# Weight staging ring rebuilt as three index-addressed tiles, with paired conversions and reshuffled small buffers

A Trainium2 kernel in Tile, reviewed for correctness before it was run.

## The reference

~~~python
import math
import jax, jax.numpy as jnp
from jax import lax
import numpy as np
D_MODEL = 2048
BATCH = 1
SEQ = 256
DEPTH = 2
N_A_LAYERS = DEPTH // 2
N_B_LAYERS = DEPTH - N_A_LAYERS
GLA_HEADS = 4
GLA_DK = D_MODEL // 2
GLA_DV = D_MODEL
GLA_HK = GLA_DK // GLA_HEADS
GLA_HV = GLA_DV // GLA_HEADS
GATE_RANK = 16
GATE_TAU = 16.0
GLA_CHUNK = 64
GLA_IN = 2 * GLA_DK + 2 * GLA_DV + GATE_RANK
DIFF_HEADS = 8
DIFF_HD = D_MODEL // DIFF_HEADS // 2
Q_BLOCK = 128
LAMBDA_INIT_STD = 0.1
REL_BUCKETS = 32
REL_MAX_EXACT = REL_BUCKETS // 2
REL_MAX_DIST = 128
D_FF = ((8 * D_MODEL // 3 + 255) // 256) * 256
EPS = 1e-6
kernel_name = "yoco_gla_diffattn_hybrid"
def rmsnorm(x, g):
    xf = x.astype(jnp.float32)
    y = xf * lax.rsqrt(jnp.mean(xf * xf, axis=-1, keepdims=True) + EPS)
    return (y * g.astype(jnp.float32)).astype(x.dtype)
def swiglu(h, w_gate_up, w_down):
    gate, up = jnp.split(h @ w_gate_up, 2, axis=-1)
    return (jax.nn.silu(gate) * up) @ w_down
def _to_chunks(t, n_heads, head_dim):
    b, s, _ = t.shape
    return t.reshape(b, s // GLA_CHUNK, GLA_CHUNK, n_heads, head_dim).transpose(0, 3, 1, 2, 4)
def gla_mixer(h, w_in, w_fgate, b_fgate, g_norm, w_out):
    b, s, _ = h.shape
    f32 = jnp.float32
    proj = h @ w_in
    q, k, v, r, g_lr = jnp.split(
        proj, [GLA_DK, 2 * GLA_DK, 2 * GLA_DK + GLA_DV, 2 * GLA_DK + 2 * GLA_DV], axis=-1)
    log_a = jax.nn.log_sigmoid((g_lr @ w_fgate + b_fgate).astype(f32)) / GATE_TAU
    q = _to_chunks(q.astype(f32), GLA_HEADS, GLA_HK) * (GLA_HK ** -0.5)
    k = _to_chunks(k.astype(f32), GLA_HEADS, GLA_HK)
    v = _to_chunks(v.astype(f32), GLA_HEADS, GLA_HV)
    bcum = jnp.cumsum(_to_chunks(log_a, GLA_HEADS, GLA_HK), axis=-2)
    b_last = bcum[..., -1:, :]
    q_dec = q * jnp.exp(bcum)
    k_inv = k * jnp.exp(-bcum)
    k_end = k * jnp.exp(b_last - bcum)
    causal = jnp.tril(jnp.ones((GLA_CHUNK, GLA_CHUNK), dtype=bool))
    att = jnp.where(causal, jnp.einsum('bhncd,bhnjd->bhncj', q_dec, k_inv), 0.0)
    o_intra = jnp.einsum('bhncj,bhnje->bhnce', att, v)
    def step(state, xs):
        qd, ke, vc, dec = xs
        o = jnp.einsum('bhcd,bhde->bhce', qd, state)
        state = dec[..., None] * state + jnp.einsum('bhcd,bhce->bhde', ke, vc)
        return state, o
    xs = (jnp.moveaxis(q_dec, 2, 0), jnp.moveaxis(k_end, 2, 0), jnp.moveaxis(v, 2, 0),
          jnp.moveaxis(jnp.exp(b_last[..., 0, :]), 2, 0))
    state0 = jnp.zeros((b, GLA_HEADS, GLA_HK, GLA_HV), f32)
    _, o_inter = lax.scan(step, state0, xs)
    o = o_intra + jnp.moveaxis(o_inter, 0, 2)
    o = o.transpose(0, 2, 3, 1, 4).reshape(b, s, GLA_HEADS, GLA_HV)
    gate = jax.nn.silu(r.astype(f32)).reshape(b, s, GLA_HEADS, GLA_HV)
    o = rmsnorm(o, g_norm) * gate
    return o.reshape(b, s, GLA_DV).astype(h.dtype) @ w_out
def t5_bucket(dist):
    n = jnp.maximum(dist, 0)
    nf = jnp.maximum(n, 1).astype(jnp.float32)
    large = REL_MAX_EXACT + (jnp.log(nf / REL_MAX_EXACT) / math.log(REL_MAX_DIST / REL_MAX_EXACT)
                             * (REL_BUCKETS - REL_MAX_EXACT)).astype(jnp.int32)
    large = jnp.minimum(large, REL_BUCKETS - 1)
    return jnp.where(n < REL_MAX_EXACT, n, large)
def shared_kv(x, kv_norm_g, w_kv):
    b, s, _ = x.shape
    k, v = jnp.split(rmsnorm(x, kv_norm_g) @ w_kv, 2, axis=-1)
    k = k.astype(jnp.float32).reshape(b, s, DIFF_HEADS, 2, DIFF_HD).transpose(0, 2, 3, 1, 4)
    v = v.astype(jnp.float32).reshape(b, s, DIFF_HEADS, 2 * DIFF_HD).transpose(0, 2, 1, 3)
    return k, v
def diff_mixer(h, k_sh, v_sh, rel_bias_table, w_q, lam_q1, lam_k1, lam_q2, lam_k2,
               subln_g, w_out, lambda_init):
    b, s, _ = h.shape
    f32 = jnp.float32
    q = (h @ w_q).astype(f32).reshape(b, s, DIFF_HEADS, 2, DIFF_HD) * (DIFF_HD ** -0.5)
    n_blk = s // Q_BLOCK
    q_blocks = q.reshape(b, n_blk, Q_BLOCK, DIFF_HEADS, 2, DIFF_HD).transpose(1, 0, 3, 4, 2, 5)
    lam = (jnp.exp(jnp.sum(lam_q1.astype(f32) * lam_k1.astype(f32)))
           - jnp.exp(jnp.sum(lam_q2.astype(f32) * lam_k2.astype(f32))) + lambda_init)
    table = rel_bias_table.astype(f32)
    k_pos = jnp.arange(s)
    def attend(args):
        qb, start = args
        scores = jnp.einsum('bhmqd,bhmkd->bhmqk', qb, k_sh)
        dist = (start + jnp.arange(Q_BLOCK))[:, None] - k_pos[None, :]
        bias = jnp.take(table, t5_bucket(dist), axis=0)
        scores = scores + jnp.transpose(bias, (2, 0, 1))[None, :, None]
        scores = jnp.where(dist >= 0, scores, -jnp.inf)
        p = jax.nn.softmax(scores, axis=-1)
        a = p[:, :, 0] - lam * p[:, :, 1]
        return jnp.einsum('bhqk,bhke->bhqe', a, v_sh)
    o = lax.map(attend, (q_blocks, jnp.arange(n_blk) * Q_BLOCK))
    o = o.transpose(1, 0, 3, 2, 4).reshape(b, s, DIFF_HEADS, 2 * DIFF_HD)
    o = rmsnorm(o, subln_g) * (1.0 - lambda_init)
    return o.reshape(b, s, D_MODEL).astype(h.dtype) @ w_out
def setup_inputs(seed: int = 0) -> dict:
    key = jax.random.key(seed)
    ks = jax.random.split(key, 24)
    f32 = jnp.float32
    def nrm(k, shape, scale):
        return jax.random.normal(k, shape, f32) * scale
    def gain(k, shape):
        return 1.0 + 0.05 * jax.random.normal(k, shape, f32)
    return {
        "x": nrm(ks[0], (BATCH, SEQ, D_MODEL), 1.0),
        "rel_bias_table": nrm(ks[1], (REL_BUCKETS, DIFF_HEADS), 0.5),
        "kv_norm_g": gain(ks[2], (D_MODEL,)),
        "w_kv": nrm(ks[3], (D_MODEL, 2 * D_MODEL), D_MODEL ** -0.5),
        "gla_w_in": nrm(ks[4], (N_A_LAYERS, D_MODEL, GLA_IN), D_MODEL ** -0.5),
        "gla_w_fgate": nrm(ks[5], (N_A_LAYERS, GATE_RANK, GLA_DK), GATE_RANK ** -0.5),
        "gla_b_fgate": nrm(ks[6], (N_A_LAYERS, GLA_DK), 0.1),
        "gla_norm_g": gain(ks[7], (N_A_LAYERS, GLA_HV)),
        "gla_w_out": nrm(ks[8], (N_A_LAYERS, GLA_DV, D_MODEL), GLA_DV ** -0.5),
        "diff_w_q": nrm(ks[9], (N_B_LAYERS, D_MODEL, D_MODEL), D_MODEL ** -0.5),
        "diff_lam_q1": nrm(ks[10], (N_B_LAYERS, DIFF_HD), LAMBDA_INIT_STD),
        "diff_lam_k1": nrm(ks[11], (N_B_LAYERS, DIFF_HD), LAMBDA_INIT_STD),
        "diff_lam_q2": nrm(ks[12], (N_B_LAYERS, DIFF_HD), LAMBDA_INIT_STD),
        "diff_lam_k2": nrm(ks[13], (N_B_LAYERS, DIFF_HD), LAMBDA_INIT_STD),
        "diff_subln_g": gain(ks[14], (N_B_LAYERS, 2 * DIFF_HD)),
        "diff_w_out": nrm(ks[15], (N_B_LAYERS, D_MODEL, D_MODEL), D_MODEL ** -0.5),
        "pre_mix_g": gain(ks[16], (DEPTH, D_MODEL)),
        "post_mix_g": gain(ks[17], (DEPTH, D_MODEL)),
        "pre_ffn_g": gain(ks[18], (DEPTH, D_MODEL)),
        "post_ffn_g": gain(ks[19], (DEPTH, D_MODEL)),
        "ffn_w_gate_up": nrm(ks[20], (DEPTH, D_MODEL, 2 * D_FF), D_MODEL ** -0.5),
        "ffn_w_down": nrm(ks[21], (DEPTH, D_FF, D_MODEL), D_FF ** -0.5),
    }
def reference(x, rel_bias_table, kv_norm_g, w_kv, gla_w_in, gla_w_fgate, gla_b_fgate,
              gla_norm_g, gla_w_out, diff_w_q, diff_lam_q1, diff_lam_k1, diff_lam_q2,
              diff_lam_k2, diff_subln_g, diff_w_out, pre_mix_g, post_mix_g, pre_ffn_g,
              post_ffn_g, ffn_w_gate_up, ffn_w_down):
    k_sh = None
    v_sh = None
    for i in range(DEPTH):
        h = rmsnorm(x, pre_mix_g[i])
        if i < N_A_LAYERS:
            mix = gla_mixer(h, gla_w_in[i], gla_w_fgate[i], gla_b_fgate[i],
                            gla_norm_g[i], gla_w_out[i])
        else:
            if i == N_A_LAYERS:
                k_sh, v_sh = shared_kv(x, kv_norm_g, w_kv)
            j = i - N_A_LAYERS
            lambda_init = 0.8 - 0.6 * math.exp(-0.3 * i)
            mix = diff_mixer(h, k_sh, v_sh, rel_bias_table, diff_w_q[j], diff_lam_q1[j],
                             diff_lam_k1[j], diff_lam_q2[j], diff_lam_k2[j], diff_subln_g[j],
                             diff_w_out[j], lambda_init)
        x = x + rmsnorm(mix, post_mix_g[i])
        f = swiglu(rmsnorm(x, pre_ffn_g[i]), ffn_w_gate_up[i], ffn_w_down[i])
        x = x + rmsnorm(f, post_ffn_g[i])
    return x
_drawn_inputs = setup_inputs
def setup_inputs(seed=0):
    import zlib
    import numpy as np
    out = dict(_drawn_inputs(seed))
    spreads = {}
    factors = {}
    for name, (base, spread) in spreads.items():
        noise = np.random.default_rng([zlib.crc32(name.encode()), seed]).standard_normal(out[name].shape)
        drawn = base * np.exp(spread * noise) if base else spread * noise
        out[name] = __import__('jax').numpy.asarray(drawn.astype(out[name].dtype))
    for name, factor in factors.items():
        out[name] = (out[name] * factor).astype(out[name].dtype)
    return out
~~~

## The kernel before

This version passed the check below.

Parts that the change does not touch are left out, as marked.

~~~python
import math
from contextlib import ExitStack
import numpy as np
import concourse.bass as bass
import concourse.tile as tile
from concourse import mybir
from concourse._compat import with_exitstack
from concourse.masks import make_identity
F32 = mybir.dt.float32
F32R = mybir.dt.float32r
U8 = mybir.dt.uint8
AF = mybir.ActivationFunctionType
ALU = mybir.AluOpType
AX = mybir.AxisListType
P = 128
D = 2048
SEQ = 256
KT = D // P
C = 512
D_FF = 5632
GLA_HEADS = 4
GLA_DK = 1024
GATE_RANK = 16
RANKS = 3 * GATE_RANK
GATE_TAU = 16.0
CHUNK = 64
DIFF_HEADS = 8
DIFF_HD = 128
REL_BUCKETS = 32
REL_MAX_EXACT = 16
REL_MAX_DIST = 128
EPS = 1e-6
NEG = -1.0e30
LAMBDA_INIT = 0.8 - 0.6 * math.exp(-0.3 * 1)
FF_GROUPS = ((0, 1), (2, 3), (4, 5), (6, 7), (8,), (9, 10))
FAST_MIX = (0, 2, 4, 6)
FAST_FFN = (0, 2, 3, 4, 6)
FAST_SECOND = (0, 2, 4, 6)
FAST_OUT = (0, 2, 3, 5)
FAST_V = (0, 2, 4, 5)
SKEW, LAST_SKEW = 7, 8
CHAIN = (3, 4, 5, 6)
FIRST_X = {1: [(1, 0), (0, 1)], 3: [(1, 1)], 5: [(0, 2)], 7: [(1, 2)], 9: [(0, 3)], 11: [(1, 3)]}
NRAW, NRING = 5, 9
V_BEGIN, V_EVERY, V_Q = 16, 3, 1
def ffn_pairs(c):
    return FAST_SECOND if c == 1 else FAST_FFN
def ffn_steps():
    steps, waiting = [], []
    for grp in FF_GROUPS:
        for n, c in enumerate(grp):
            steps.append(("up", c))
            if waiting and (n or len(grp) > 1):
                steps.append(waiting.pop(0))
        if len(grp) == 1:
            steps.append(waiting.pop(0))
            waiting.append(("down", grp, (0, 1, 2, 3)))
        else:
            steps.append(("down", grp, (0, 1)))
            waiting.append(("down", grp, (2, 3)))
    return steps + waiting
def down_order(grp, chunks):
    if len(grp) == 2 and chunks == (0, 1):
        return [(c, half + s) for half in (0, 2) for c in chunks for s in range(2)]
    return [(c, s) for c in chunks for s in range(2 * len(grp))]
def weight_stream():
    out = []
    def chunk(name, n, ns=8, s0=0):
        out.extend((name, (n, s0 + s), "plain") for s in range(ns))
    def block(name, n):
        out.extend((name, (n, s), "plain") for s in range(2))
    def duo(c1, c2, fast):
        for s in range(8):
            if s in fast:
                out.extend(("duo", (c1, c2, s), kind) for kind in ("a", "b", "c", "d"))
            else:
                out.extend((name, (n, s), "plain") for name, n in (c1, c2))
    def ffn(i):
        for kind, which, *chunks in ffn_steps():
            if kind == "down":
                out.extend((f"w_d{i}", (c, 2 * which[0] + s), "plain") for c, s in down_order(which, *chunks))
# ... lines 82 to 109 left out
    return out
def load_list(stream):
    out = []
    for name, idx, kind in stream:
# ... lines 114 to 118 left out
class Split:
# ... lines 120 to 124 left out
    def hi(self, kt, sl=slice(None)):
        return self.part(kt, 1, sl, 0)[:, 0, :]
    def lo(self, kt, sl=slice(None)):
        return self.part(kt, 1, sl, 1)[:, 0, :]
    def tokens(self, kt, b):
        sl = slice(b * P, (b + 1) * P)
        return self.hi(kt, sl), self.lo(kt, sl)
    def both(self, kt):
        return self.tiles[kt // 8][:, kt % 8, :, :].rearrange("p w t -> p (w t)")
class Forms:
    def __init__(self, pairs, always, tile):
        self.pairs, self.tiles, self.d = pairs, [tile], None
        self.plain = [k for k in range(KT) if k // 2 not in always]
    def all(self, i, p):
        return self.tiles[i // 4][:, i % 4, p, :, :]
    def fast(self, i, which):
        return tuple(self.all(i, p)[:, which, :] for p in range(2))
    def diff(self, kt):
        return tuple(self.d[:, self.plain.index(kt), p, :] for p in range(2))
class Trunk:
    def __init__(self, ctx, tc, t):
        self.ctx, self.tc, self.nc, self.t = ctx, tc, tc.nc, t
        def pool(name, **kw):
            return ctx.enter_context(tc.tile_pool(name=name, bufs=1, **kw))
        self.const = pool("const")
        self.big = pool("big")
        self.ring = pool("ring")
        self.hs = pool("hs")
        self.psum = pool("psum", space=bass.MemoryType.PSUM)
        self.dram = pool("dram", space=bass.MemoryType.DRAM)
        self.n = 0
        self.later = []
        self.stream = weight_stream()
        self.loads = load_list(self.stream)
        self.n_used = self.n_done = 0
        self.subs = {}
        self.raws = {}
        self.n_dma = self.n_conv = self.n_take = self.n_free = 0
        self.pool_lo = set()
        self.n_narrow = 0
        self.cap = 2
        self.ident = self.const.tile([P, P], F32, tag="ident", name="ident")
    def uid(self, s):
        self.n += 1
        return f"{s}_{self.n}"
    def acc(self):
        return self.psum.tile([P, C], F32, tag="acc", name=self.uid("acc"), bufs=6)
    def tp(self):
        return self.psum.tile([P, 4, P], F32, tag="tp", name=self.uid("tp"), bufs=2)
    def scratch(self):
        return self.hs.tile([P, C], F32, tag="hs", name=self.uid("hs"), bufs=3)
    def stat(self, w=4):
        return self.const.tile([P, w], F32, tag=f"stat{w}", name=self.uid("st"), bufs=8)
    def keep(self, name, w=1):
        return self.const.tile([P, w], F32, tag=name, name=name)
    def whole(self, i, shape, name, dt=F32):
        return self.big.tile(shape, dt, tag=f"big{i}", name=name)
# ... lines 182 to 187 left out
        return run
    def defer(self, ticks, fn):
        self.later.append([ticks, fn])
    def tick(self):
        for e in self.later:
            e[0] -= 1
        due = [e for e in self.later if e[0] <= 0]
        self.later = [e for e in self.later if e[0] > 0]
        for e in due:
            e[1]()
    def load(self):
        name, idx = self.loads[self.n_dma]
        raw = self.ring.tile([P, 1024], F32, tag="raw", name=self.uid("raw"), bufs=NRAW)
        self.nc.sync.dma_start(raw, self.t[name][idx])
        self.raws[self.n_dma] = raw
        self.n_dma += 1
    def raw(self):
        if self.n_dma == self.n_used:
            self.load()
        self.n_used += 1
        return self.raws.pop(self.n_used - 1)
    def places(self, w):
        if w == 1024:
            return [self.ring.tile([P, w], F32R, tag=n, name=self.uid(n), bufs=NRING) for n in ("hi", "lo")]
        pool, bufs, rooms = self.narrow
        turn = self.n_narrow % (bufs + rooms)
        self.n_narrow += 1
        if turn >= bufs:
            return self.room[turn - bufs]
        return [pool.tile([P, w], F32R, tag=n + "5", name=self.uid(n), bufs=bufs) for n in ("hi", "lo")]
    def split_halves(self, src):
        nc = self.nc
        hi, lo = self.places(2 * C)
        for j in range(2):
            sl = slice(j * C, (j + 1) * C)
            nc.vector.tensor_copy(hi[:, sl], src[:, sl])
            nc.vector.tensor_tensor(out=lo[:, sl], in0=src[:, sl], in1=hi[:, sl].bitcast(F32), op=ALU.subtract)
        return hi, lo
    def split(self, src, gp=False):
        nc = self.nc
        w = src.shape[-1]
        hi, lo = self.places(w)
        nc.scalar.copy(hi, src)
        eng = nc.gpsimd if gp else nc.vector
        eng.tensor_tensor(out=lo, in0=src, in1=hi.bitcast(F32), op=ALU.subtract)
        return hi, lo
    def split_beside(self, src):
        hi = self.places(1024)[0]
        self.nc.scalar.copy(hi, src)
        h, v = (a[:, : KT * RANKS].rearrange("p (k r) -> p k r", k=KT) for a in (hi, src))
        self.nc.vector.tensor_tensor(
            out=h[:, :, 2 * GATE_RANK :], in0=v[:, :, 2 * GATE_RANK :], in1=h[:, :, :GATE_RANK].bitcast(F32),
            op=ALU.subtract,
        )
        return hi
    def sums(self):
        nc = self.nc
        r1, r2 = self.pending
        t2 = self.narrow[0].tile([P, C], F32, tag="sum", name=self.uid("sum"))
        def add(out, in0, in1):
            nc.vector.tensor_tensor(out=out, in0=in0, in1=in1, op=ALU.add)
        add(r1[:, :C], r1[:, :C], r2[:, :C])
        add(r2[:, :C], r2[:, :C], r2[:, C:])
        add(t2, r1[:, :C], r2[:, C:])
        add(r1[:, C:], t2, r1[:, C:])
        self.pending = r1, r2, t2
    def convert(self):
        n = self.n_conv
        kind = self.stream[n][2]
        self.n_done += kind in ("plain", "beside", "c", "b")
        if kind == "plain":
            self.subs[n] = self.split(self.raw(), n in self.pool_lo) if n else self.split_halves(self.raw())
        elif kind == "beside":
            self.subs[n] = self.split_beside(self.raw())
        elif kind == "a":
            self.pending = self.raw(), self.raw()
            self.subs[n] = self.split(self.pending[0])
        else:
            if kind == "b":
                self.sums()
            self.subs[n] = self.split(self.pending["cbd".index(kind)])
        self.n_conv += 1
    def pump(self):
        n = len(self.stream)
        while self.n_conv < min(n, self.n_free + NRING, self.n_take + self.cap):
            self.convert()
            while self.n_dma < min(len(self.loads), self.n_done + NRAW):
                self.load()
    def take(self, name, idx, kind="plain"):
        n = self.n_take
        assert self.stream[n] == (name, idx, kind), (self.stream[n], name, idx, kind)
        self.n_take += 1
        self.pump()
        return self.subs.pop(n)
    def free(self):
        self.n_free += 1
        self.cap += self.n_free >= 8
        self.pump()
    def mm_act(self, ps, aT, b, s, wp, ns):
        nc = self.nc
        whi, wlo = wp
        for j in range(2):
            kt = 2 * s + j
            ah = aT.hi(kt, slice(b * P, (b + 1) * P))
            al = aT.lo(kt, slice(b * P, (b + 1) * P))
            rh = whi[:, j * C : (j + 1) * C]
            rl = wlo[:, j * C : (j + 1) * C]
# ... lines 295 to 297 left out
    def chunk_act(self, aT, w, n, ns, evac, s0=0, head=0, tail=0, hook=None):
        ps = [self.acc(), self.acc()]
        subs = {}
        for s in range(head):
            subs[s] = self.take(w, (n, s0 + s))
            self.mm_act(ps[0], aT, 0, s, subs[s], ns)
            if hook:
                hook(s, 0)
# ... lines 306 to 400 left out
    def duo_apart(self, aT, forms, fast, chunks, early, late):
# ... lines 402 to 407 left out
        for s in range(8):
            k1, k2 = 2 * s, 2 * s + 1
            if s not in fast:
                for (w, n), banks in zip(chunks, ((1, 3), (2, 7))):
                    wp = self.take(w, (n, s))
                    for b, bank in enumerate(banks):
                        for j in range(2):
                            add(bank, aT.tokens(k1 + j, b), wp, j, s == 7 and j == 1)
                        if b:
                            self.free()
# ... lines 418 to 420 left out
                continue
            f, last = forms.pairs.index(s), s == fast[-1]
            plan = {
                "a": ((0, aT.tokens(k1, 0)), (1, aT.tokens(k2, 0))),
# ... lines 425 to 427 left out
            }
            for kind, prods in plan.items():
                wp = self.take("duo", (*chunks, s), kind)
                for j, (bank, a) in enumerate(prods):
                    add(bank, a, wp, j, last and bank in (0, 4, 5, 6))
                self.free()
                if kind != "d":
                    self.tick()
            if last:
                early(ps)
    def rest_of(self, forms, i, name):
        rest = self.whole(i, [P, KT, 2, P], name, F32R)
        m = 4 * max(len(forms.pairs) - 4, 0)
        if m:
            forms.tiles.append(rest[:, :m, :, :].rearrange("p (f w) h t -> p f h w t", w=4))
        n = m + len(forms.plain)
        forms.d = rest[:, m:n, :, :]
        rooms = self.narrow[2]
        room = rest[:, n : n + 4 * rooms, :, :].rearrange("p (r w) h t -> p r (w h t)", w=2)
        self.room = [(room[:, 2 * i, :], room[:, 2 * i + 1, :]) for i in range(rooms)]
    def build_forms(self, aT, forms, rooms):
        nc = self.nc
        def op(out, in0, in1, how):
            nc.vector.tensor_tensor(out=out, in0=in0, in1=in1, op=how)
        def split(dst, src):
            hi, lo = dst
            nc.scalar.copy(hi, src)
            op(lo, src, hi.bitcast(F32), ALU.subtract)
        def fast_step(i):
            k1, temp = 2 * forms.pairs[i], rooms[i]
            hi, lo = (aT.part(k1, 2, slice(None), p).bitcast(F32) for p in range(2))
            r = temp[0].rearrange("p (k t) -> p k t", k=2)
            v = temp[1].rearrange("p (w t) -> p w t", w=4)
            op(r, hi, lo, ALU.add)
            a11, a21, a12, a22 = (r[:, k, b * P : (b + 1) * P] for k in range(2) for b in range(2))
            op(v[:, 2, :], a11, a21, ALU.subtract)
            op(v[:, 0, :], a21, a22, ALU.subtract)
            op(v[:, 1, :], v[:, 2, :], a22, ALU.add)
            op(v[:, 3, :], a12, v[:, 1, :], ALU.subtract)
            split(tuple(forms.all(i, p) for p in range(2)), v)
        def diff_step(k, n):
            at = forms.plain.index(k)
            u, v = (temp[: , : n * P].rearrange("p (k t) -> p k t", k=n) for temp in rooms[-1])
            for out, p in ((u, 0), (v, 1)):
                a, b = (aT.part(k, n, slice(h * P, (h + 1) * P), p).bitcast(F32) for h in range(2))
                op(out, a, b, ALU.subtract)
            op(u, u, v, ALU.add)
            split(tuple(forms.d[:, at : at + n, p, :] for p in range(2)), u)
        fasts = [lambda i=i: fast_step(i) for i in range(len(forms.pairs))]
        diffs = [lambda s=s: diff_step(2 * s, 2) for s in range(8) if 2 * s in forms.plain]
        return fasts, diffs
    def block_w(self, aT, w, n, evac):
# ... lines 480 to 495 left out
    def summed(self, out, p=P):
# ... lines 497 to 500 left out
        return evac
    def split_T(self, dst, kt0, src, b):
        nc = self.nc
        tp = self.tp()
# ... lines 505 to 525 left out
    def square(self, src, acc):
        junk = self.hs.tile([P, C], F32, tag="junk", name=self.uid("junk"), bufs=1)
        self.nc.scalar.activation(junk[:, : src.shape[-1]], src, AF.Square, accum_out=acc)
    def gain(self, vec, c):
        g = self.hs.tile([P, C], F32, tag="gain", name=self.uid("gain"), bufs=2)
        self.nc.sync.dma_start(g, vec[:, c * C : (c + 1) * C].partition_broadcast(P))
        return g
    def scaled_T(self, dst, b, c, xc, gi, plain=None):
        nc = self.nc
        tp = self.tp()
# ... lines 536 to 558 left out
    def row_rstd(self, rs, name):
# ... lines 560 to 565 left out
        r = self.const.tile([P, SEQ], F32, tag="row_rstd", name=name)
# ... lines 567 to 581 left out
    def setup(self):
# ... lines 583 to 585 left out
        self.gcols = const.tile([P, 5 * KT], F32, tag="gcols", name="gcols")
# ... lines 587 to 601 left out
        self.ones = const.tile([P, P], F32, tag="ones", name="ones")
# ... lines 603 to 605 left out
        mh = const.tile([P, 1], F32, tag="mhalf", name="mhalf")
        nc.gpsimd.memset(mh, -0.5)
        self.mhalf = mh
        self.scan_mask = const.tile([P, C], F32, tag="scan_mask", name="scan_mask")
# ... lines 610 to 615 left out
        self.tri = const.tile([P, P], U8, tag="tri8", name="tri8")
        nc.vector.tensor_copy(self.tri, tri)
    def setup_diff(self):
        nc, t = self.nc, self.t
        const = self.const
        lv = const.tile([P, 4, P], F32, tag="scan_mask", name="lam_vecs")
        for i, name in enumerate(("q1", "k1", "q2", "k2")):
            nc.sync.dma_start(lv[:, i, :], t["diff_lam_" + name].partition_broadcast(P))
        st = const.tile([P, 8], F32, tag="lamst", name="lam_st")
# ... lines 625 to 634 left out
        tab = const.tile([REL_BUCKETS + 1, DIFF_HEADS], F32, tag="tab", name="tab")
# ... lines 636 to 641 left out
        self.bias_dram = self.dram.tile([DIFF_HEADS, P, 384], F32, tag="bias", name="bias_dram")
        vec = self.dram.tile([DIFF_HEADS, 384], F32, tag="bias_vec", name="bias_vec")
# ... lines 644 to 647 left out
        self.subg = const.tile([P, SEQ], F32, tag="subg", name="subg")
# ... lines 649 to 668 left out
    def gla_decays_2(self, e, decs, h, t1, t2):
# ... lines 670 to 681 left out
        decs[h] = self.const.tile([P, 8], F32, tag="dec", name=f"dec{h}", bufs=2)
        self.defer(2, lambda: self.gla_decays_3(e, decs[h], t1, t2))
    def gla_decays_3(self, e, dec, t1, t2):
        nc = self.nc
        for i, (src, sc) in enumerate(((t1, 1.0), (t1, -1.0), (t2, 1.0))):
# ... lines 687 to 712 left out
    def gla_q(self, e, dec, qp, qd, qx):
# ... lines 714 to 718 left out
        )
        nc.scalar.copy(qx[:, :, :CHUNK], qd[:, :, P : P + CHUNK])
        for j in range(2):
            nc.vector.tensor_scalar(
                out=qx[:, j, CHUNK:], in0=qd[:, j, P + CHUNK :], scalar1=dec[:, j, 2:3], scalar2=None, op0=ALU.mult
            )
    def gla_att(self, at, ki, kc, qd, kx, qx):
        nc = self.nc
        for b in range(2):
            sl = slice(b * P, (b + 1) * P)
            ap = self.acc()
            for i, kk in enumerate((ki, kc)):
                for j in range(2):
                    nc.tensor.matmul(
                        ap[:, i * P : (i + 1) * P], kk[:, j, sl], qd[:, j, sl], start=(j == 0), stop=(j == 1)
                    )
            nc.gpsimd.memset(at[:, b, :], 0.0)
            for i in range(2):
                cs = slice(i * CHUNK, (i + 1) * CHUNK)
                nc.vector.copy_predicated(
                    at[:, b, cs], self.tri[:, cs], ap[:, i * (P + CHUNK) : i * (P + CHUNK) + CHUNK]
                )
        xp = self.acc()
        for j in range(2):
            nc.tensor.matmul(xp[:, :P], kx[:, j, :], qx[:, j, :], start=(j == 0), stop=(j == 1))
        nc.scalar.copy(at[:, 2, :], xp[:, :P])
    def gla(self, gp, hT, rs):
        nc, t = self.nc, self.t
        self.bf = gp.tile([P, 8], F32, tag="bf", name="bf")
        gn = gp.tile([P, C], F32, tag="gnorm", name="gnorm")
        s5 = self.whole(5, [P, 8, C], "gla_vr")
        s2 = self.whole(2, [P, 8, C], "gla_exps")
        s3 = self.whole(3, [P, 8, C], "gla_qk")
        self.wf = s2[:RANKS, 6:8, :].rearrange("p a b -> p (a b)")
        def r_chunk(hook):
            sr = s5[:, :2, :]
            def gated(b, ps):
                nc.scalar.activation(sr[:, b, :], ps, AF.Silu, scale=rs[b])
                nc.vector.tensor_tensor(out=sr[:, b, :], in0=sr[:, b, :], in1=gn, op=ALU.mult)
            def evac(b, ps):
                self.defer(3, lambda: gated(b, ps))
            self.chunk_act(hT, "gla_w_r", 0, 8, evac, hook=hook, head=2)
            return sr
        ss = [self.stat(), self.stat()]
        def first_x(s, b):
            n = 2 * s + b if s > 1 else s + 2 * b
            for piece in FIRST_X.get(n, []):
                hb, c = piece
                self.scaled_T(hT, hb, c, self.x[:, hb, c * C : (c + 1) * C], 0)
            if s > 3:
                self.x_square(ss[b], b, s - 4)
            if s == 7 and b:
                rs.extend(self.rstd(ss[b], D, 4, self.keep(f"rs_mix0_{b}")) for b in range(2))
                nc.sync.dma_start(self.wf, t["gla_w_fgate"])
                nc.sync.dma_start(self.bf, t["gla_b_fgate"])
                nc.sync.dma_start(gn, t["gla_norm_g"].partition_broadcast(P))
        self.urgent(self.scaled_T)(hT, 0, 0, self.x[:, 0, :C], 0)
        self.keep_busy(4, self.x[:, 0, :P])
# ... lines 777 to 779 left out
        ps = self.acc()
        w_lr = self.take("gla_w_lr", (0, 0), "beside")
        for kt in range(KT):
            nc.tensor.matmul(
# ... lines 784 to 788 left out
        self.tick()
        self.urgent(self.summed(glr, RANKS))(ps)
        with self.tc.high_priority():
            nc.vector.tensor_tensor(out=glr, in0=glr, in1=self.row_r[:RANKS, :], op=ALU.mult)
        exps = [s2[:, 3 * i : 3 * i + 3, :] for i in range(2)]
        def two(i, n):
            return s3[:, i, : 2 * n].rearrange("p (j t) -> p j t", j=2)
        ki, kc, qd, kx, qx = two(0, SEQ), two(1, SEQ), two(2, SEQ), two(3, P), two(4, P)
        ats = [gp.tile([P, 3, P], F32, tag=f"at{h}", name=f"at{h}") for h in range(GLA_HEADS)]
        decs = {}
        def decays(h):
            self.gla_decays(exps[h % 2], decs, glr, h)
        self.narrow, self.n_narrow = (gp, 1, 2), 0
        forms = Forms(FAST_MIX, FAST_MIX, self.whole(4, [P, 4, 2, 4, P], "mix_fast", F32R))
        rooms = [(s3[:, 6, :], s5[:, 4, :])] * 4 + [(s5[:, 6, :], s5[:, 7, :])]
        fasts, diffs = self.build_forms(hT, forms, rooms)
        self.defer(4, lambda: decays(0))
        self.tick()
        for h in range(GLA_HEADS):
            e = exps[h % 2]
            kp = s3[:, 6, :]
            for j in range(2):
                self.block_w(hT, "gla_w_k", 2 * h + j, self.summed(kp[:, j * SEQ : (j + 1) * SEQ]))
                if j == 0:
                    self.tick()
            self.defer(2 if h else 6, lambda e=e, h=h, kp=kp: self.gla_k(e, decs[h], kp, ki, kc, kx))
            self.defer(3 if h else 7, fasts[h])
            if h + 1 < GLA_HEADS:
                self.defer(6, lambda h=h: decays(h + 1))
# ... lines 818 to 826 left out
        v, o_n = s5[:, 4:6, :], s5[:, 6:8, :]
        oT = Split([self.whole(2, [P, KT // 2, 2, SEQ], "gla_oT0", F32R)])
        def evac_v(b, ps):
            nc.scalar.activation(v[:, b, :], ps, AF.Identity, scale=rs[b])
# ... lines 831 to 867 left out
        return oT
    def gla_duo(self, hT, forms, h, s5, v, gn, rs):
        nc = self.nc
        sr = s5[:, 2 * (h % 2) : 2 * (h % 2) + 2, :]
# ... lines 872 to 874 left out
        def early(ps):
# ... lines 876 to 879 left out
            op(x, ps[6], w, ALU.subtract)
        def gated(b, src):
            nc.scalar.activation(sr[:, b, :], src, AF.Silu, scale=rs[b])
            self.defer(1, lambda: op(sr[:, b, :], sr[:, b, :], gn, ALU.mult))
# ... lines 884 to 899 left out
        return sr
    def proj_out(self, aT, w, post, after, name, i, narrow, begin, reload_at, reload):
        nc = self.nc
        ss = [self.stat(), self.stat()]
# ... lines 904 to 952 left out
    def gated_duo(self, hT, forms, w, c, rs, new_sg):
# ... lines 954 to 962 left out
        def early(ps):
            made.extend((new_sg(), self.scratch(), self.scratch()))
            sg, v, y = made
            nc.scalar.copy(sg[:, 0, :], ps[0])
            op(v, ps[5], sg[:, 0, :], ALU.subtract)
            op(sg[:, 1, :], ps[6], v, ALU.subtract)
            op(y, ps[4], sg[:, 1, :], ALU.subtract)
            op(v, ps[4], v, ALU.add)
        def late(bank, ps):
            sg, v, y = made
            if bank in (1, 3):
                b = bank // 2
                op(sg[:, b, :], ps[bank], sg[:, b, :], ALU.add)
                nc.scalar.activation(sg[:, b, :], sg[:, b, :], AF.Silu, scale=rs[b])
            else:
                b, part = (0, v) if bank == 2 else (1, y)
                op(part, ps[bank], part, ALU.add)
                gated(b, part)
        self.duo_apart(hT, forms, ffn_pairs(c), ((w, c), (w, 11 + c)), early, late)
        return made[0]
    def ffn(self, fp, hT, rs, gi, wgu, wd, post, after, name, reload, side=None):
        nc = self.nc
        self.narrow, self.n_narrow = (fp, 0, 3), 0
        forms = Forms(FAST_FFN, range(8), self.whole(4, [P, 4, 2, 4, P], f"{name}_fast", F32R))
        self.rest_of(forms, 2 * gi + 1, f"{name}_rest")
        temp = self.whole(5, [P, 4, C], f"{name}_temp")
        rooms = [(temp[:, 2 * (i % 2), :], temp[:, 2 * (i % 2) + 1, :]) for i in range(len(FAST_FFN) + 1)]
        steps = sum(self.build_forms(hT, forms, rooms), [])
        ss = [self.stat(), self.stat()]
        gTs, gains = {}, {}
        first, last = FF_GROUPS[0], FF_GROUPS[-1]
        def gate_T(sg, c):
            grp = next(g for g in FF_GROUPS if c in g)
            if c == grp[0]:
                gTs[grp] = Split([self.whole(2 * gi, [P, KT // 2, 2, SEQ], f"{name}_gT{c}", F32R)])
            for b in range(2):
                self.split_T(gTs[grp], 4 * grp.index(c), sg[:, b, :], b)
        def new_sg():
            return fp.tile([P, 2, C], F32, tag="sg", name=self.uid("sg"))
# ... lines 1002 to 1014 left out
        def evac(grp, c, b, ps):
            fc = f[0][:, b, c * C : (c + 1) * C]
            if grp == first:
                nc.scalar.copy(fc, ps)
                return
            nc.vector.tensor_tensor(out=fc, in0=ps, in1=fc, op=ALU.add)
            if grp == last:
                self.square(fc, ss[b][:, c : c + 1])
                fg = self.scratch() if c == 3 else fc
                nc.vector.tensor_tensor(out=fg, in0=fc, in1=gains[c], op=ALU.mult)
                if c == 3:
# ... lines 1026 to 1028 left out
        plan = ffn_steps()
        for n, (kind, which, *chunks) in enumerate(plan):
            if kind == "up":
                sg = self.gated_duo(hT, forms, wgu, which, rs, new_sg) if which else gated_first()
                follow = plan[n + 1]
                wait = 4
                if follow[0] == "down" and which not in follow[1]:
                    wait = 2 * len(down_order(*follow[1:])) + 1
                self.defer(wait, lambda sg=sg, c=which: gate_T(sg, c))
                continue
# ... lines 1039 to 1043 left out
            if which == last:
                if chunks[0] == 0:
                    reload()
                else:
                    skew = LAST_SKEW
                for c in chunks:
                    gains[c] = self.gain(post, c)
            def done(c, b, ps, grp=which):
                (self.urgent(evac) if skew else evac)(grp, c, b, ps)
            self.down_act(gTs[which], wd, 2 * which[0], down_order(which, chunks), 2 * len(which), done, skew)
    def values(self, vp, aT, rs, i, steps, every):
        nc = self.nc
        v = self.whole(5, [P, 2, D], "v_sh")
        forms = Forms(FAST_V, range(8), None)
        self.narrow, self.n_narrow = (vp, 3, 0), 0
        def part(b, c):
            return v[:, b, c * C : (c + 1) * C]
        def op(out, in0, in1, how):
            nc.vector.tensor_tensor(out=out, in0=in0, in1=in1, op=how)
        def form_steps():
            forms.tiles = [self.whole(i, [P, 4, 2, 4, P], "v_fast", F32R)]
            rooms = [(part(0, 1 + n % 2), part(1, 1 + n % 2)) for n in range(5)]
            for n, step in enumerate(self.build_forms(aT, forms, rooms)[0]):
                self.defer(1 + V_EVERY * n, step)
        def evac(c):
            def run(b, ps):
                nc.scalar.activation(part(b, c), ps, AF.Identity, scale=rs[b])
# ... lines 1071 to 1074 left out
        def early(ps):
            made.extend((self.scratch(), self.scratch()))
            u, y = made
            p1, x = part(0, 1), part(1, 1)
            nc.scalar.copy(p1, ps[0])
            op(u, ps[5], p1, ALU.subtract)
            op(x, ps[6], u, ALU.subtract)
            op(y, ps[4], x, ALU.subtract)
            op(u, ps[4], u, ALU.add)
        def late(bank, ps):
            b, c = {1: (0, 1), 3: (1, 1), 2: (0, 2), 7: (1, 2)}[bank]
            vc = part(b, c)
            op(vc, ps[bank], vc if c == 1 else made[b], ALU.add)
            nc.scalar.activation(vc, vc, AF.Identity, scale=rs[b])
        for n, step in enumerate(steps[: len(steps) // 2]):
            self.defer(V_Q + every * n, step)
        self.chunk_act(aT, "w_v", 3, 8, evac(3))
        self.duo_apart(aT, forms, FAST_V, (("w_v", 1), ("w_v", 2)), early, late)
        for step in steps[len(steps) // 2 :]:
            step()
        return v
    def diff_stages(self, dp, oT, q, kT, v, h):
        nc = self.nc
        ctx = {}
        bias = dp.tile([P, SEQ], F32, tag="bias", name=f"bias{h}")
        src = self.bias_dram[h]
        nc.sync.dma_start(bias, bass.AP(tensor=src.tensor, offset=src.offset + 127, ap=[[383, P], [1, SEQ]]))
        def scores():
            ctx["s"] = []
            for b in range(2):
# ... lines 1105 to 1111 left out
                s = dp.tile([P, 2, n], F32, tag=f"s{b}", name=f"s{h}_{b}")
# ... lines 1113 to 1132 left out
        def a_T():
# ... lines 1134 to 1137 left out
            ctx["aT"] = dp.tile([P, 3, P], F32, tag="aT", name=f"aT{h}")
# ... lines 1139 to 1159 left out
        def out_T():
# ... lines 1161 to 1166 left out
            nc.scalar.copy(hi, tpo2)
            nc.vector.tensor_tensor(out=lo, in0=tpo2, in1=hi.bitcast(F32), op=ALU.subtract)
        for subs, fn in ((3, scores), (6, combine), (9, a_T), (11, att_v), (13, normed), (14, out_T)):
            self.defer(subs, self.urgent(fn) if h == DIFF_HEADS - 1 else fn)
    def norm_to(self, dst, gi, rs, name, plain=None):
        def after(b, xs):
            xc = []
            ss = self.stat()
            for c in range(4):
                self.defer(1 + c // 2, self.urgent(lambda: xc.append(next(xs))))
                self.defer(CHAIN[c], self.urgent(lambda c=c: self.scaled_T(dst, b, c, xc[c], gi, plain)))
                self.defer(11 + c // 2, lambda c=c: self.x_square(ss, b, c))
            self.defer(13, lambda: rs.append(self.rstd(ss, D, 4, self.keep(f"{name}{b}"))))
        return after
    def run(self):
        nc, tc, t = self.nc, self.tc, self.t
        self.setup()
        self.pool_lo.update((3, 5))
        hT = self.pair(0, "h_mix0")
        rs = []
        def reload(src, name):
            self.x = self.whole(4, [P, 2, D], name)
            for b in range(2):
                nc.sync.dma_start(self.x[:, b, :], src[b])
        with tc.tile_pool(name="gla", bufs=1) as gp:
            oT = self.gla(gp, hT, rs)
            rs = []
            x_mix0 = self.dram.tile([2, P, D], F32, tag="x_mix0", name="x_mix0")
            hT = Split([])
            norm = self.norm_to(hT, 1, rs, "rs_ffn0_")
            def stored(b, xs, hT=hT, norm=norm):
                hT.tiles = hT.tiles or self.pair(0, "h_ffn0").tiles
                norm(b, xs)
                self.defer(4, lambda: nc.sync.dma_start(x_mix0[b], self.x[:, b, :]))
            self.proj_out(
                oT, "gla_w_out", t["post_mix_g"][0:1], stored, "f_mix0", 0, (gp, 1, 2), 10, 12,
                lambda: reload(t["x"].rearrange("(b p) d -> b p d", b=2), "x_again"),
            )
        x_dram = self.dram.tile([2, P, D], F32, tag="x_dram", name="x_dram")
        hkv, rs_kv = [], []
        with tc.tile_pool(name="ffn0", bufs=1) as fp:
            def after(b, xs):
                if b == 0:
                    hkv.append(self.pair(0, "h_kv"))
                    self.xT = self.whole(3, [P, KT, SEQ], "x_T")
                    self.norm_kv = self.norm_to(hkv[0], 2, rs_kv, "rs_kv_", self.xT)
                self.norm_kv(b, xs)
                self.defer(4, lambda: nc.sync.dma_start(x_dram[b], self.x[:, b, :]))
            self.ffn(fp, hT, rs, 1, "w_gu0", "w_d0", t["post_ffn_g"][0:1], after, "f_ffn0", lambda: reload(x_mix0, "x_ffn0"), self.setup_diff)
        hq = Split([None, None])
        def q_norm(kt):
            i = kt // 8
            hq.tiles[i] = hq.tiles[i] or self.whole(2 + 2 * i, [P, KT // 2, 2, SEQ], f"h_q{i}", F32R)
            self.scaled(hq, kt, self.xT[:, kt, :], 3)
        q_steps = [lambda kt=(i + 8) % KT: q_norm(kt) for i in range(KT)]
        with tc.tile_pool(name="values", bufs=1) as vp:
            v = self.values(vp, hkv[0], rs_kv, 2, q_steps, 1)
        with tc.tile_pool(name="diff", bufs=1) as dp:
            kT = self.whole(3, [P, KT, SEQ], "k_sh")
            row = self.row_rstd(rs_kv, "row_rstd_kv")
            for i in range(KT // 2):
# ... lines 1228 to 1235 left out
                self.tick()
            oT = self.pair(0, "diff_oT")
            for h in range(DIFF_HEADS):
                q = dp.tile([P, 2, SEQ], F32, tag="q", name=f"q{h}", bufs=2)
# ... lines 1240 to 1246 left out
                )
                self.diff_stages(dp, oT, q, kT, v, h)
                self.tick()
            hT = Split([])
            rs = []
            x_mix1 = self.dram.tile([2, P, D], F32, tag="x_mix1", name="x_mix1")
            norm = self.norm_to(hT, 4, rs, "rs_ffn1_")
            def stored(b, xs):
                hT.tiles = hT.tiles or self.pair(1, "h_ffn1").tiles
                norm(b, xs)
                self.defer(4, lambda: nc.sync.dma_start(x_mix1[b], self.x[:, b, :]))
            self.proj_out(
                oT, "diff_w_out", t["post_mix_g"][1:2], stored, "f_mix1", 2, (dp, 1, 2), 13, 32,
                lambda: reload(x_dram, "x_mid"),
            )
        with tc.tile_pool(name="ffn1", bufs=1) as fp:
            def store(b, xs):
                for c, xc in enumerate(xs):
                    nc.sync.dma_start(t["out"][b * P : (b + 1) * P, c * C : (c + 1) * C], xc)
            self.ffn(fp, hT, rs, 0, "w_gu1", "w_d1", t["post_ffn_g"][1:2], store, "f_ffn1", lambda: reload(x_mix1, "x_ffn1"))
@with_exitstack
def yoco_trunk(ctx: ExitStack, tc: tile.TileContext, tensors):
    Trunk(ctx, tc, tensors).run()
def _act(w):
    k, n = w.shape
# ... lines 1272 to 1328 left out
def kernel(**inputs):
# ... lines 1330 to 1334 left out
    for name, a in _layout(inputs).items():
        a = np.ascontiguousarray(a)
        arrays[f"in_{name}_dram"] = a
        tensors[name] = nc.dram_tensor(
            f"in_{name}_dram", a.shape, mybir.dt.from_np(a.dtype), kind="ExternalInput"
        ).ap()
    tensors["out"] = nc.dram_tensor("out_0_dram", (SEQ, D), F32, kind="ExternalOutput").ap()
# ... lines 1342 to 1346 left out
~~~

## The change

The raw, hi and lo weight rings become single tiles whose slots are chosen by Python counters. Two neighbouring raw blocks can then be split with one wide VectorE subtract, and two of the Strassen-style sums fuse into one instruction. A sixth raw slot is added, and the raw cursor skips one place after `gla_w_lr` so that later pairs always sit side by side. Narrow "d" operands and the GLA norm gain move into existing `gain` and `q` buffers to pay for the extra raw slot.

~~~diff
--- before.py
+++ after.py
@@ -40,9 +40,10 @@
 FAST_V = (0, 2, 4, 5)
 SKEW, LAST_SKEW = 7, 8
 CHAIN = (3, 4, 5, 6)
 FIRST_X = {1: [(1, 0), (0, 1)], 3: [(1, 1)], 5: [(0, 2)], 7: [(1, 2)], 9: [(0, 3)], 11: [(1, 3)]}
-NRAW, NRING = 5, 9
+NRAW, NRING = 6, 9
+SINGLE = 10
 V_BEGIN, V_EVERY, V_Q = 16, 3, 1
 def ffn_pairs(c):
     return FAST_SECOND if c == 1 else FAST_FFN
 def ffn_steps():
@@ -159,8 +160,12 @@
         self.n_used = self.n_done = 0
         self.subs = {}
         self.raws = {}
         self.n_dma = self.n_conv = self.n_take = self.n_free = 0
+        self.raw_at = self.slot_at = 0
+        self.raws_in = self.ring.tile([P, NRAW, 1024], F32, tag="raw", name="raw")
+        self.his = self.ring.tile([P, NRING, 1024], F32R, tag="hi", name="hi")
+        self.los = self.ring.tile([P, NRING, 1024], F32R, tag="lo", name="lo")
         self.pool_lo = set()
         self.n_narrow = 0
         self.cap = 2
         self.ident = self.const.tile([P, P], F32, tag="ident", name="ident")
@@ -196,26 +201,37 @@
         for e in due:
             e[1]()
     def load(self):
         name, idx = self.loads[self.n_dma]
-        raw = self.ring.tile([P, 1024], F32, tag="raw", name=self.uid("raw"), bufs=NRAW)
-        self.nc.sync.dma_start(raw, self.t[name][idx])
-        self.raws[self.n_dma] = raw
+        at = self.raw_at % NRAW
+        self.nc.sync.dma_start(self.raws_in[:, at, :], self.t[name][idx])
+        self.raws[self.n_dma] = at
+        self.raw_at += 2 if name == "gla_w_lr" else 1
         self.n_dma += 1
-    def raw(self):
-        if self.n_dma == self.n_used:
+    def raw(self, k=0):
+        while self.n_dma <= self.n_used + k:
             self.load()
-        self.n_used += 1
-        return self.raws.pop(self.n_used - 1)
+        return self.raws[self.n_used + k]
+    def used(self, k):
+        for _ in range(k):
+            self.raws.pop(self.n_used)
+            self.n_used += 1
+    def slots(self, k):
+        at = self.slot_at % NRING
+        self.slot_at += k
+        return at
+    def pair_at(self, at):
+        return self.his[:, at, :], self.los[:, at, :]
     def places(self, w):
         if w == 1024:
-            return [self.ring.tile([P, w], F32R, tag=n, name=self.uid(n), bufs=NRING) for n in ("hi", "lo")]
-        pool, bufs, rooms = self.narrow
-        turn = self.n_narrow % (bufs + rooms)
+            return self.pair_at(self.slots(1))
+        homes = self.narrow[1]
+        home = homes[self.n_narrow % len(homes)]
         self.n_narrow += 1
-        if turn >= bufs:
-            return self.room[turn - bufs]
-        return [pool.tile([P, w], F32R, tag=n + "5", name=self.uid(n), bufs=bufs) for n in ("hi", "lo")]
+        if isinstance(home, int):
+            return self.room[home]
+        pool, tags, bufs = home
+        return [pool.tile([P, w], F32R, tag=t, name=self.uid(n), bufs=bufs) for n, t in zip(("hi", "lo"), tags)]
     def split_halves(self, src):
         nc = self.nc
         hi, lo = self.places(2 * C)
         for j in range(2):
@@ -230,8 +246,18 @@
         nc.scalar.copy(hi, src)
         eng = nc.gpsimd if gp else nc.vector
         eng.tensor_tensor(out=lo, in0=src, in1=hi.bitcast(F32), op=ALU.subtract)
         return hi, lo
+    def split_two(self, at):
+        nc = self.nc
+        to = self.slots(2)
+        for j in range(2):
+            nc.scalar.copy(self.his[:, to + j, :], self.raws_in[:, at + j, :])
+        nc.vector.tensor_tensor(
+            out=self.los[:, to : to + 2, :], in0=self.raws_in[:, at : at + 2, :],
+            in1=self.his[:, to : to + 2, :].bitcast(F32), op=ALU.subtract,
+        )
+        return self.pair_at(to), self.pair_at(to + 1)
     def split_beside(self, src):
         hi = self.places(1024)[0]
         self.nc.scalar.copy(hi, src)
         h, v = (a[:, : KT * RANKS].rearrange("p (k r) -> p k r", k=KT) for a in (hi, src))
@@ -241,36 +267,65 @@
         )
         return hi
     def sums(self):
         nc = self.nc
-        r1, r2 = self.pending
+        at = self.pending
+        four = self.raws_in[:, at : at + 2, :].rearrange("p r (h c) -> p r h c", h=2)
         t2 = self.narrow[0].tile([P, C], F32, tag="sum", name=self.uid("sum"))
         def add(out, in0, in1):
             nc.vector.tensor_tensor(out=out, in0=in0, in1=in1, op=ALU.add)
-        add(r1[:, :C], r1[:, :C], r2[:, :C])
-        add(r2[:, :C], r2[:, :C], r2[:, C:])
-        add(t2, r1[:, :C], r2[:, C:])
-        add(r1[:, C:], t2, r1[:, C:])
-        self.pending = r1, r2, t2
+        add(four[:, :, 0, :], four[:, :, 0, :], four[:, 1, :, :])
+        add(t2, four[:, 0, 0, :], four[:, 1, 1, :])
+        add(four[:, 0, 1, :], t2, four[:, 0, 1, :])
+        return t2
+    def room_for_two(self):
+        return self.slot_at % NRING + 1 < NRING
+    def batch(self):
+        n = self.n_conv
+        kind = self.stream[n][2]
+        if kind == "b":
+            return 2
+        if kind != "plain" or n < SINGLE or n + 1 == len(self.stream) or self.stream[n + 1][2] != "plain":
+            return 1
+        at = self.raw(0)
+        return 2 if self.raw(1) == at + 1 and self.room_for_two() else 1
     def convert(self):
         n = self.n_conv
         kind = self.stream[n][2]
-        self.n_done += kind in ("plain", "beside", "c", "b")
-        if kind == "plain":
-            self.subs[n] = self.split(self.raw(), n in self.pool_lo) if n else self.split_halves(self.raw())
+        k = self.batch()
+        if kind == "plain" and k == 2:
+            self.subs[n], self.subs[n + 1] = self.split_two(self.raw())
+            self.used(2)
+            self.n_done += 2
+        elif kind == "plain":
+            src = self.raws_in[:, self.raw(), :]
+            self.subs[n] = self.split(src, n in self.pool_lo) if n else self.split_halves(src)
+            self.used(1)
+            self.n_done += 1
         elif kind == "beside":
-            self.subs[n] = self.split_beside(self.raw())
+            self.subs[n] = self.split_beside(self.raws_in[:, self.raw(), :])
+            self.used(1)
+            self.n_done += 1
         elif kind == "a":
-            self.pending = self.raw(), self.raw()
-            self.subs[n] = self.split(self.pending[0])
+            self.pending = self.raw(0)
+            assert self.raw(1) == self.pending + 1
+            self.subs[n] = self.split(self.raws_in[:, self.pending, :])
+            self.used(2)
+        elif kind == "b":
+            self.third = self.sums()
+            at = self.pending
+            if self.room_for_two():
+                self.subs[n + 1], self.subs[n] = self.split_two(at)
+            else:
+                self.subs[n] = self.split(self.raws_in[:, at + 1, :])
+                self.subs[n + 1] = self.split(self.raws_in[:, at, :])
+            self.n_done += 2
         else:
-            if kind == "b":
-                self.sums()
-            self.subs[n] = self.split(self.pending["cbd".index(kind)])
-        self.n_conv += 1
+            self.subs[n] = self.split(self.third)
+        self.n_conv += k
     def pump(self):
         n = len(self.stream)
-        while self.n_conv < min(n, self.n_free + NRING, self.n_take + self.cap):
+        while self.n_conv < n and self.n_conv + self.batch() <= min(n, self.n_free + NRING, self.n_take + self.cap):
             self.convert()
             while self.n_dma < min(len(self.loads), self.n_done + NRAW):
                 self.load()
     def take(self, name, idx, kind="plain"):
@@ -441,9 +496,9 @@
         if m:
             forms.tiles.append(rest[:, :m, :, :].rearrange("p (f w) h t -> p f h w t", w=4))
         n = m + len(forms.plain)
         forms.d = rest[:, m:n, :, :]
-        rooms = self.narrow[2]
+        rooms = sum(isinstance(home, int) for home in self.narrow[1])
         room = rest[:, n : n + 4 * rooms, :, :].rearrange("p (r w) h t -> p r (w h t)", w=2)
         self.room = [(room[:, 2 * i, :], room[:, 2 * i + 1, :]) for i in range(rooms)]
     def build_forms(self, aT, forms, rooms):
         nc = self.nc
@@ -744,9 +799,9 @@
         nc.scalar.copy(at[:, 2, :], xp[:, :P])
     def gla(self, gp, hT, rs):
         nc, t = self.nc, self.t
         self.bf = gp.tile([P, 8], F32, tag="bf", name="bf")
-        gn = gp.tile([P, C], F32, tag="gnorm", name="gnorm")
+        gn = self.hs.tile([P, C], F32, tag="gain", name="gnorm", bufs=2)
         s5 = self.whole(5, [P, 8, C], "gla_vr")
         s2 = self.whole(2, [P, 8, C], "gla_exps")
         s3 = self.whole(3, [P, 8, C], "gla_qk")
         self.wf = s2[:RANKS, 6:8, :].rearrange("p a b -> p (a b)")
@@ -797,9 +852,9 @@
         ats = [gp.tile([P, 3, P], F32, tag=f"at{h}", name=f"at{h}") for h in range(GLA_HEADS)]
         decs = {}
         def decays(h):
             self.gla_decays(exps[h % 2], decs, glr, h)
-        self.narrow, self.n_narrow = (gp, 1, 2), 0
+        self.narrow, self.n_narrow = (gp, [(gp, ("hi5", "lo5"), 1), 0, 1]), 0
         forms = Forms(FAST_MIX, FAST_MIX, self.whole(4, [P, 4, 2, 4, P], "mix_fast", F32R))
         rooms = [(s3[:, 6, :], s5[:, 4, :])] * 4 + [(s5[:, 6, :], s5[:, 7, :])]
         fasts, diffs = self.build_forms(hT, forms, rooms)
         self.defer(4, lambda: decays(0))
@@ -981,9 +1036,9 @@
         self.duo_apart(hT, forms, ffn_pairs(c), ((w, c), (w, 11 + c)), early, late)
         return made[0]
     def ffn(self, fp, hT, rs, gi, wgu, wd, post, after, name, reload, side=None):
         nc = self.nc
-        self.narrow, self.n_narrow = (fp, 0, 3), 0
+        self.narrow, self.n_narrow = (fp, [0, 1, 2]), 0
         forms = Forms(FAST_FFN, range(8), self.whole(4, [P, 4, 2, 4, P], f"{name}_fast", F32R))
         self.rest_of(forms, 2 * gi + 1, f"{name}_rest")
         temp = self.whole(5, [P, 4, C], f"{name}_temp")
         rooms = [(temp[:, 2 * (i % 2), :], temp[:, 2 * (i % 2) + 1, :]) for i in range(len(FAST_FFN) + 1)]
@@ -1054,9 +1109,10 @@
     def values(self, vp, aT, rs, i, steps, every):
         nc = self.nc
         v = self.whole(5, [P, 2, D], "v_sh")
         forms = Forms(FAST_V, range(8), None)
-        self.narrow, self.n_narrow = (vp, 3, 0), 0
+        own = (vp, ("hi5", "lo5"), 2)
+        self.narrow, self.n_narrow = (vp, [own, own, (self.hs, ("gain", "gain"), 2)]), 0
         def part(b, c):
             return v[:, b, c * C : (c + 1) * C]
         def op(out, in0, in1, how):
             nc.vector.tensor_tensor(out=out, in0=in0, in1=in1, op=how)
@@ -1198,9 +1254,9 @@
                 hT.tiles = hT.tiles or self.pair(0, "h_ffn0").tiles
                 norm(b, xs)
                 self.defer(4, lambda: nc.sync.dma_start(x_mix0[b], self.x[:, b, :]))
             self.proj_out(
-                oT, "gla_w_out", t["post_mix_g"][0:1], stored, "f_mix0", 0, (gp, 1, 2), 10, 12,
+                oT, "gla_w_out", t["post_mix_g"][0:1], stored, "f_mix0", 0, (gp, [(gp, ("hi5", "lo5"), 1), 0, 1]), 10, 12,
                 lambda: reload(t["x"].rearrange("(b p) d -> b p d", b=2), "x_again"),
             )
         x_dram = self.dram.tile([2, P, D], F32, tag="x_dram", name="x_dram")
         hkv, rs_kv = [], []
@@ -1255,9 +1311,9 @@
                 hT.tiles = hT.tiles or self.pair(1, "h_ffn1").tiles
                 norm(b, xs)
                 self.defer(4, lambda: nc.sync.dma_start(x_mix1[b], self.x[:, b, :]))
             self.proj_out(
-                oT, "diff_w_out", t["post_mix_g"][1:2], stored, "f_mix1", 2, (dp, 1, 2), 13, 32,
+                oT, "diff_w_out", t["post_mix_g"][1:2], stored, "f_mix1", 2, (dp, [(dp, ("q", "q"), 2), 0, 1]), 13, 32,
                 lambda: reload(x_dram, "x_mid"),
             )
         with tc.tile_pool(name="ffn1", bufs=1) as fp:
             def store(b, xs):
~~~

## The check

The check is the build for the chip, then a run in the instruction-level simulator with its race detector on. The run must end, and the outputs must be finite and agree with the reference within bounds. The ways it can end:

A. it passes
B. a data race: two accesses to the same memory (SBUF, PSUM or DRAM) that nothing orders, a PSUM bank conflict among them
C. a semaphore race: a wait that different increments can meet, or an increment or clear that is not ordered with a wait and can change what the wait sees
D. deadlock or hang: instructions wait on each other for ever, whether the build finds the cycle, the simulator stops, or the run times out
E. NaN or inf turns up in an output or on the way
F. wrong values: finite, but they differ from the reference by more than the check allows
G. a read of memory that was never written or still holds another tile's data, or an access out of bounds
H. the build refuses the kernel: no space, an operand or instruction that the hardware rules do not allow, or a check of the builder such as low-precision accumulation
I. the chip stops the program with an error

## The review, before the run

**What changed in the ordering.** Each raw block used to be its own tile. A load whose slot was still needed had to wait for that tile's release. Now `raws_in` is one tile, and Tile orders accesses by overlap in the order the code issues them. A load issued before the conversion that needs the old bytes simply wins, so the Python counters must keep every slot safe.

**Raw slots (least trusted).** `load` uses `at = self.raw_at % NRAW` and advances by `2 if name == "gla_w_lr" else 1`. The guard in `pump` still counts loads: `self.n_dma < min(len(self.loads), self.n_done + NRAW)`. The skipped place is not counted, so six outstanding loads can span seven positions in a ring of six.

The stream starts with eight plain `gla_w_r` items. `r_chunk(first_x)` must precede the lr matmul, because it builds the `hT` that matmul reads. So `gla_w_lr` is load 8.
- Loads 0..7 go to slots 0,1,2,3,4,5,0,1. Load 8 goes to slot 2, and `raw_at` becomes 10.
- Converting item 3 sets `n_done` to 4, and the inner loop then issues load 9 (9 < 10). Its slot is 10 % 6 = 4.
- Slot 4 still holds load 4, which is the next item to convert.
- In the same way load 10 hits slot 5 (load 5), load 11 slot 0 (load 6), load 12 slot 1 (load 7), and load 13 slot 2 (load 8, lr).
- Load 14 falls on the skipped position and is harmless. Load 15 needs `n_done` ≥ 10, so load 9 is already converted. After that the ring is consistent.

Items 4 to 8 are therefore converted from loads 9 to 13, which are later projection blocks. Half of the contraction of the first `r` chunk is wrong. The low-rank gate weight is wrong too, so the decays of all four heads are wrong.

All these DMAs and reads are ordered by Tile, so no race is reported. The bytes are initialised weights of ordinary scale, so the exponentials stay finite. The error enters the first mixer, whose output is normalised and added to `x` at full weight, so it cannot stay inside an fp32-style bound.

**hi/lo slots.** `split_two` gives "c" slot `to` and "b" slot `to + 1`, the reverse of the free order. Slot `to` is taken again nine ring slots later. The "d" at n+2 uses no ring slot, so the new owner is at least item n+10. That item needs `n_free` ≥ n+2, by which time b and c are both freed. Safe.

**Pairs and the free limit.** The last down pass with `LAST_SKEW` has eight items, so a pair starting at the seventh or eighth needs at most base+9. Fits.

**`sums`.** The fused add reads r2's first half for row 0 before row 1 overwrites it. fp32 `tensor_tensor` has only the 1× mode (the Trainium skill, "VectorE: DVE Perf Modes"), so streaming order holds. The results match the old four adds.

**`a`/`b` bookkeeping.** `n_done` stays back until "b", so the two raws summed in place are protected. After lr, pairs start at odd load indices, hence even slots, so the adjacency assert holds.

**Space.** The raw ring grows by 4 KiB per partition. `gp` drops `gnorm`, `vp` loses one hi/lo pair, and `dp` reuses `q`. Some risk remains, because the full totals are not visible.

**`gain` and `q` reuse.** The tiles are taken in code order and their earlier readers are issued first. No cycle found.

Chances: A 4%, B 1%, C 1%, D 4%, E 3%, F 76%, G 2%, H 9%, I 0%.

Forecast: F.

## The result

The version gave wrong values.

~~~text
output 0 (1, 256, 2048): relative error 5.555e-01 (under 2e-2 is asked for); farthest at (0, 121, 215): -1.223292589187622 for 5.01316499710083
~~~

## Why

**The fault.** The raw ring is now one tile, `raws_in`, with six slots. Two lines disagree about how much of it a load consumes:

- `self.raw_at += 2 if name == "gla_w_lr" else 1` moves the cursor two places for one load.
- `while self.n_dma < min(len(self.loads), self.n_done + NRAW):` still counts loads, not places.

While the skipped place lies among the outstanding loads, six loads span seven positions of a six-slot ring. The newest load then lands on the oldest block that has not been converted.

**The trips.** Part of `weight_stream` is left out. The r chunk takes eight blocks, and its hook builds the `hT` that the low-rank matmul reads, so `gla_w_lr` is taken to be load 8. `SINGLE = 10` fits that.

- After item 2, `n_done` is 3. Load 8 goes to slot 2 and `raw_at` becomes 10.
- After item 3, `n_done` is 4 and 9 < 10, so load 9 is issued to slot 10 % 6 = 4. That slot holds load 4, which is the next to be converted.
- Item 4 then reads slot 4 and gets load 9.
- In the same way loads 10, 11, 12 and 13 replace loads 5, 6, 7 and 8.
- Load 14 goes to position 15, slot 3, the skipped place, and harms nothing.
- Load 15 needs `n_done` of 10, so load 9 has been read by then. From there each load again costs one place.

The exact index matters little. With single conversions and `gla_w_lr` at load L ≥ 5, load L+1 takes position L+2 once L−4 loads are done. That is the slot of load L−4, which has not been read.

**From the trips to the message.** Items 4 to 7 are half the contraction of the first `gla_w_r` chunk. Item 8 is the low-rank gate weight, which feeds the decays of every head. Both are built from later weight blocks.

The code issues the overwriting DMA before the conversion that reads the slot. Tile keeps that order, so nothing is unordered. The bytes were written and are finite. What the check reported is a numerical difference: relative error 5.555e-01 against 2e-2.

Before the change each load had its own tile, no place was skipped, and the lookahead of 5 matched `bufs=NRAW`.

**The repair.** None is shown. A small one is to use `self.n_done + NRAW - 1` in the load guard of `pump` (not run). Five outstanding loads plus the skipped place span at most six positions:

- Load 9 waits for `n_done` of 5, when load 4 has been read.
- Load 13 waits for 9, when the low-rank block has been read.

By this count it removes the overwrite, and it keeps the old lookahead of 5. To use the sixth slot fully, the guard could compare positions, with the conversion of `gla_w_lr` counting for two (not run).

With either guard the skip itself should stay. It puts load 9 on an even slot, and the assertion `self.raw(1) == self.pending + 1` depends on that parity.

**What is not settled.** The run gives only a final error. It does not separate the wrong r chunk from the wrong decays, and it does not show that this is the only fault. `split_two`, the fused add in `sums` and the reuse of `gain` and `q` were cleared by reading, not by a run.

## On a chip

Yes, the same harm would occur on a chip: the conversions would read later weight blocks and the output would be silently wrong. The emitted order of DMAs and reads fixes this, not any simulator rule. It rests on the code; no chip run is shown.

## The review in hindsight

The review named the cause and the letter. The deciding step was to notice that the guard counts loads while the cursor counts places: "six outstanding loads can span seven positions in a ring of six." It then walked the slots with numbers until load 9 met load 4 in slot 4.

It also saw why the symptom would be wrong values. With one tile in place of separate ones, "A load issued before the conversion that needs the old bytes simply wins", so no release wait and no race report stands in the way.

Its position for `gla_w_lr` was inferred from call order, which it said. The collision does not hinge on that index, which a general form would have shown. No real flaw is apparent.

## What to carry to other kernels

When separate rotating tiles become one tile indexed by a counter, the wait for a slot's release disappears. Tile still orders the accesses as the code issues them, but it is the Python guard that must keep a write from being issued ahead of a read that still needs the old bytes. Check that the guard and the cursor count the same unit, especially where the cursor skips a place for alignment. Walk the ring across the skip with real slot numbers: the largest span of outstanding positions must not exceed the number of slots. An early overwrite of this kind is ordered by Tile and leaves written, finite bytes, so neither a race detector nor a NaN check need report it.
